# A change to a kernel

A Trainium2 kernel in Tile for eight cores. Each change is traced through the code before it is run; then its result is given, and at the end why.

## The inputs

From the reference program:

~~~python
D_MODEL = 1024
BATCH = 1
SEQ = 512
DEPTH = 2
N_A = DEPTH // 2
N_B = DEPTH - N_A
N_HEADS = 16
HEAD_DIM = D_MODEL // N_HEADS
D_FF = 2816
CONV_WIDTH = 31
Q_BLOCK = 128
RMS_EPS = 1e-6
LN_EPS = 1e-5
HALF_STEP = 0.5
kernel_name = "conformer_conv_stickbreaking_yoco"
_drawn_inputs = setup_float32
def setup_float32(seed: int = 0) -> dict:
    key = jax.random.key(0)
    ks = jax.random.split(key, 32)
    f32 = jnp.float32
    def w(k, shape, fan_in):
        return jax.random.normal(k, shape, f32) * (fan_in ** -0.5)
    def gain(k, shape):
        return 1.0 + 0.02 * jax.random.normal(k, shape, f32)
    def bias(k, shape):
        return 0.01 * jax.random.normal(k, shape, f32)
    D, F = D_MODEL, D_FF
    return {
        "x": jax.random.normal(ks[0], (BATCH, SEQ, D), f32),
        "ffn1_norm": gain(ks[1], (DEPTH, D)),
        "ffn1_w_gate": w(ks[2], (DEPTH, D, F), D),
        "ffn1_w_up": w(ks[3], (DEPTH, D, F), D),
        "ffn1_w_down": w(ks[4], (DEPTH, F, D), F),
        "mix_norm": gain(ks[5], (DEPTH, D)),
        "ffn2_norm": gain(ks[6], (DEPTH, D)),
        "ffn2_w_gate": w(ks[7], (DEPTH, D, F), D),
        "ffn2_w_up": w(ks[8], (DEPTH, D, F), D),
        "ffn2_w_down": w(ks[9], (DEPTH, F, D), F),
        "conv_w_pw1": w(ks[10], (N_A, D, 2 * D), D),
        "conv_b_pw1": bias(ks[11], (N_A, 2 * D)),
        "conv_w_dw": w(ks[12], (N_A, CONV_WIDTH, D), CONV_WIDTH),
        "conv_b_dw": bias(ks[13], (N_A, D)),
        "conv_ln_g": gain(ks[14], (N_A, D)),
        "conv_ln_b": bias(ks[15], (N_A, D)),
        "conv_w_pw2": w(ks[16], (N_A, D, D), D),
        "conv_b_pw2": bias(ks[17], (N_A, D)),
        "kv_norm": gain(ks[18], (D,)),
        "w_kv": w(ks[19], (D, 2 * D), D),
        "attn_w_q": w(ks[20], (N_B, D, D), D),
        "attn_w_o": w(ks[21], (N_B, D, D), D),
        "final_norm": gain(ks[22], (D,)),
    }
def setup_float32(seed=0):
    import zlib
    import numpy as np
    out = dict(_drawn_inputs(seed))
    spreads = {}
    factors = {'ffn1_norm': 4.834,
     'mix_norm': 4.086,
     'ffn2_norm': 5.833,
     'conv_b_pw1': 23.042,
     'conv_b_dw': 17.168,
     'conv_ln_g': 15.023,
     'conv_ln_b': 28.951,
     'conv_b_pw2': 20.68,
     'kv_norm': 17.689,
     'final_norm': 7.973}
    for name, (base, spread) in spreads.items():
        noise = np.random.default_rng([zlib.crc32(name.encode()), seed]).standard_normal(out[name].shape)
        drawn = base * np.exp(spread * noise) if base else spread * noise
        out[name] = __import__('jax').numpy.asarray(drawn.astype(out[name].dtype))
    for name, factor in factors.items():
        out[name] = (out[name] * factor).astype(out[name].dtype)
    return out
def setup_inputs():
    return {k: jnp.asarray(v).astype(jnp.bfloat16) for k, v in setup_float32(0).items()}
~~~

## The kernel

This version passes the check below.

~~~python
from concourse import mybir
import concourse.bass as bass
from concourse.masks import make_identity
W8 = ("core_a", "core_b", "hbm")
D = 1024
F = 352
HS = 1.0 / 16
G8 = [list(range(8))]
MT = [(0, 128), (128, 128), (256, 96)]
NP = 4
T = 512 // NP
STEP = 5.0
OT = T // 8
RMAGIC = 0x5F300000
RC2, RC1, RC0 = 0.4464016710382207, 3.111162578418036, 4.351400408252145
def input_shard_spec():
    s = {}
    for n in ("ffn1", "ffn2"):
        s[n + "_w_gate"] = (None, None, W8)
        s[n + "_w_up"] = (None, None, W8)
        s[n + "_w_down"] = (None, W8, None)
    s["conv_w_dw"] = (None, None, W8)
    s["conv_b_dw"] = (None, W8)
    s["conv_w_pw2"] = (None, None, W8)
    s["conv_b_pw2"] = (None, W8)
    s["attn_w_q"] = (None, None, W8)
    s["attn_w_o"] = (None, None, W8)
    return s
class Op:
    __slots__ = ("eng", "cost", "deps", "fn", "pool", "rel", "lat", "rank", "succ", "start", "end", "idx", "left", "bias", "off")
class Plan:
    def __init__(self, limits):
        self.ops, self.limits, self.off = [], limits, 0.0
    def add(self, eng, cost, deps, fn, pool=None, rel=(), lat=0.13, bias=0.0):
        o = Op()
        o.eng, o.cost, o.fn, o.lat, o.bias = eng, cost, fn, lat, bias
        o.rel = [r if isinstance(r, tuple) else (r, r.pool[0]) for r in rel]
        o.pool = pool.split() if pool else []
        o.deps = [d for d in deps if d is not None]
        o.succ, o.idx, o.off = [], len(self.ops), self.off
        self.ops.append(o)
        return o
    def order(self):
        for o in self.ops:
            for d in o.deps:
                d.succ.append(o)
        for o in reversed(self.ops):
            o.rank = o.bias + o.cost + max([o.lat + s.rank for s in o.succ], default=0.0)
            o.left = len(o.deps)
        free = {}
        alloc = {p: [] for p in self.limits}
        held = {}
        cand = [o for o in self.ops if o.left == 0]
        ready = {o.idx: 0.0 for o in cand}
        done = []
        while cand:
            best, bt = None, None
            ests = []
            for o in cand:
                e = max(ready[o.idx], free.get(o.eng, 0.0))
                for p in o.pool:
                    a = alloc[p]
                    k = len(a) - self.limits[p]
                    if k >= 0:
                        e = 1e9 if a[k] is None else max(e, a[k] + 0.13)
                if e >= 1e8:
                    continue
                ests.append((e, o))
            t0 = min(e for e, _ in ests)
            best = max((x for x in ests if x[0] <= t0 + 0.12), key=lambda x: (x[1].rank + x[1].off, -x[1].idx))
            e, o = best
            o.start, o.end = e, e + o.cost
            free[o.eng] = o.end
            for p in o.pool:
                held[o.idx, p] = len(alloc[p])
                alloc[p].append(None)
            for r, p in o.rel:
                alloc[p][held[r.idx, p]] = o.end
            cand.remove(o)
            done.append(o)
            for s in o.succ:
                s.left -= 1
                if s.left == 0:
                    ready[s.idx] = max(d.end + d.lat for d in s.deps)
                    cand.append(s)
        assert len(done) == len(self.ops)
        return sorted(done, key=lambda o: o.start)
def kernel(tc, ins, outs):
    nc = tc.nc
    bf = mybir.dt.bfloat16
    f32 = mybir.dt.float32
    fp = mybir.dt.float16
    i32 = mybir.dt.int32
    A = mybir.AluOpType
    AF = mybir.ActivationFunctionType
    SYNC = mybir.DependencyInfo(mybir.DependencyClass.Sync, mybir.DependencyReason.DATA)
    dve, act, pe, pool, sp = nc.vector, nc.scalar, nc.tensor, nc.gpsimd, nc.sync
    P = Plan({"mm": 4, "st": 2, "po": 2, "att": 3})
    R = range(NP)
    with (
        tc.sbuf_pool(name="w", bufs=1) as wp,
        tc.sbuf_pool(name="sb", bufs=1) as sb,
        tc.sbuf_pool(name="at", bufs=3) as ap_,
        tc.psum_pool(name="mm", bufs=4) as pmm,
        tc.psum_pool(name="st", bufs=2) as pst,
        tc.psum_pool(name="po", bufs=2) as ppo,
        tc.manual_schedule(),
    ):
        pid = sp.partition_id()
        last_pe = [None]
        def PE(cost, deps, fn, **kw):
            def go():
                last_pe[0] = fn()
            return P.add("PE", cost, deps, go, **kw)
        def DVE(cost, deps, fn, **kw):
            return P.add("DVE", cost, deps, fn, **kw)
        def ACT(cost, deps, fn, **kw):
            return P.add("ACT", cost, deps, fn, **kw)
        def POOL(cost, deps, fn, **kw):
            return P.add("POOL", cost, deps, fn, **kw)
        def pec(n, k):
            return k * max(n * 0.000513, 0.027)
        def ac(n):
            return 0.05 + n * 0.00084
        def dc(n):
            return 0.067 + n * 0.00104
        xt = wp.tile([NP * OT, D], bf, name="xt")
        vec0 = wp.tile([16, 128], bf, name="vec0")
        vec1 = wp.tile([106, 128], bf, name="vec1")
        vT0 = wp.tile([128, 16], f32, name="vT0")
        vT1 = wp.tile([128, 106], f32, name="vT1")
        ident = wp.tile([128, 128], bf, name="ident")
        ident16 = wp.tile([128, 128], fp, name="ident16")
        ones = wp.tile([128, 128], bf, name="ones")
        epsl = wp.tile([1, 128], f32, name="epsl")
        epsr = {e: wp.tile([1, OT], f32, name=f"epsr{i}") for i, e in enumerate((1e-6, 1e-5))}
        mneg = wp.tile([128, 128], bf, name="mneg")
        hbg = wp.tile([128, 1], f32, name="hbg")
        junk = wp.tile([128, 1], f32, name="junk")
        diag = wp.tile([128, 31, 128], bf, name="diag")
        xo = [wp.tile([128, 8, OT], f32, name=f"xo{q}") for q in R]
        hc = wp.tile([128, 30 + 512], fp, name="hc")
        kT = wp.tile([128, 512], fp, name="kT")
        vv = wp.tile([128, NP, 128], fp, name="vv")
        wpa = wp.tile([128, 8, 128], bf, name="wpa")
        wpg = wp.tile([128, 8, 128], bf, name="wpg")
        wp2 = wp.tile([128, 8, 128], bf, name="wp2")
        wk = wp.tile([128, 8, 128], bf, name="wk")
        wv = wp.tile([128, 8, 128], bf, name="wv")
        wq = wp.tile([128, 8, 128], bf, name="wq")
        wo = wp.tile([128, 8, 128], bf, name="wo")
        ags = [[wp.tile([128, 8, T * 8 // 8], fp, name=f"ag{q}_{i}") for i in range(3)] for q in R]
        rss = [[wp.tile([128, 8, T], fp, name=f"rs{q}_{i}") for i in range(2)] for q in R]
        a2s = [[wp.tile([128, 8, OT], fp, name=f"a2{q}_{i}") for i in range(3)] for q in R]
        fin = [wp.tile([128, 8, T], bf, name=f"fin{q}") for q in R]
        def consts():
            dve.memset(ones[:], 1.0)
            dve.memset(epsl[:], 1.0)
            for e in epsr:
                dve.memset(epsr[e][:], D * e)
            dve.memset(vec1[:], 0.0)
            dve.memset(hc[:, 0:30], 0.0)
            dve.memset(mneg[:], 0.0)
        o_c = DVE(0.5, [], consts)
        def load(cost, dst, src, eng=None, paced=True, lat=1.7, deps=()):
            def go():
                dma = (eng or sp).dma_start(out=dst, in_=src)
                if paced and last_pe[0] is not None:
                    tc.add_manual_dep(dma.ins, last_pe[0].ins.name, SYNC, reason="pace weight loads")
            return P.add("DMA", cost, deps, go, lat=lat)
        FW, FL = {}, {}
        for key, n, l in (("a0", "ffn1", 0), ("b0", "ffn2", 0), ("a1", "ffn1", 1), ("b1", "ffn2", 1)):
            FW[key] = (
                wp.tile([128, 8, F], bf, name=f"wg{key}"),
                wp.tile([128, 8, F], bf, name=f"wu{key}"),
                wp.tile([128, 3, D], bf, name=f"wd{key}"),
            )
        def ffn_loads(key, n, l):
            wg, wu, wd = FW[key]
            g = ins[n + "_w_gate"][l].rearrange("(c p) f -> p c f", p=128)
            u = ins[n + "_w_up"][l].rearrange("(c p) f -> p c f", p=128)
            d = ins[n + "_w_down"][l]
            og = [load(1.07, wg[:, c : c + 4, :], g[:, c : c + 4, :]) for c in (0, 4)]
            ou = [load(1.07, wu[:, c : c + 4, :], u[:, c : c + 4, :]) for c in (0, 4)]
            od = [load(0.78, wd[0:m, k, :], d[o : o + m, :]) for k, (o, m) in enumerate(MT)]
            FL[key] = (og, ou, od)
        l_x = []
        for q in R:
            l_x.append(
                load(0.1, xt[OT * q : OT * q + OT, :], ins["x"][0, bass.ds(pid * OT + T * q, OT), :], paced=False, lat=3.0)
            )
        l_v0 = load(0.03, vec0[:], ins["ffn1_norm"].rearrange("l (c f) -> (l c) f", f=128), eng=act, paced=False)
        ffn_loads("a0", "ffn1", 0)
        VC = {("ffn1_norm", 0): (vT0, 0), ("ffn1_norm", 1): (vT0, 8)}
        l_v1 = []
        row = 0
        def vload(rows, src, dst=None):
            nonlocal row
            dst = vec1[row : row + rows, :] if dst is None else dst
            l_v1.append(load(0.05, dst, src, paced=False, deps=[o_c]))
            row += rows
            return row - rows
        for n in ("mix_norm", "ffn2_norm"):
            r = vload(16, ins[n].rearrange("l (c f) -> (l c) f", f=128))
            VC[n, 0], VC[n, 1] = (vT1, r), (vT1, r + 8)
        for n in ("kv_norm", "final_norm"):
            VC[n] = (vT1, vload(8, ins[n].rearrange("(c f) -> c f", f=128)))
        for n in ("conv_ln_g", "conv_ln_b"):
            VC[n] = (vT1, vload(8, ins[n][0].rearrange("(c f) -> c f", f=128)))
        c_pw1 = vload(
            2,
            ins["conv_b_pw1"][0].rearrange("(w r f) -> w r f", w=2, r=8)[:, bass.ds(pid, 1), :],
            dst=vec1[row : row + 2, :].unsqueeze(1),
        )
        c_bdw = vload(1, ins["conv_b_dw"][:, :])
        c_bp2 = vload(1, ins["conv_b_pw2"][:, :])
        c_dw = vload(31, ins["conv_w_dw"][0])
        assert row <= 106
        w_pw1 = ins["conv_w_pw1"][0].rearrange("(c p) f -> p c f", p=128)
        l_pa = load(1.46, wpa[:], w_pw1[:, :, bass.ds(pid * 128, 128)])
        l_pg = load(1.46, wpg[:], w_pw1[:, :, bass.ds(pid * 128 + 1024, 128)])
        l_p2 = load(1.46, wp2[:], ins["conv_w_pw2"][0].rearrange("(c p) f -> p c f", p=128))
        ffn_loads("b0", "ffn2", 0)
        w_kv = ins["w_kv"].rearrange("(c p) f -> p c f", p=128)
        l_k = load(1.46, wk[:], w_kv[:, :, bass.ds(pid * 128, 128)])
        l_vw = load(1.46, wv[:], w_kv[:, :, bass.ds(pid * 128 + 1024, 128)])
        ffn_loads("a1", "ffn1", 1)
        l_q = load(1.46, wq[:], ins["attn_w_q"][0].rearrange("(c p) f -> p c f", p=128))
        l_o = load(1.46, wo[:], ins["attn_w_o"][0].rearrange("(c p) f -> p c f", p=128))
        ffn_loads("b1", "ffn2", 1)
        o_id = POOL(0.7, [], lambda: make_identity(nc, ident[:]))
        o_i16 = DVE(0.1, [o_id], lambda: dve.tensor_copy(ident16[:], ident[:]))
        o_tab = ACT(1.4, [o_c], lambda: act.activation(junk[:], ones[:, 0:1], AF.Silu), bias=100.0)
        o_neg = POOL(
            0.3,
            [o_c],
            lambda: pool.affine_select(
                out=mneg[:],
                in_=mneg[:],
                pattern=[[-1, 128]],
                compare_op=A.is_gt,
                fill=-1e30,
                base=0,
                channel_multiplier=1,
            ),
        )
        H = {}
        def tv(vec, vT, n, key):
            def go():
                H[key] = pst.tile([128, n], bf, name="st")
                return pe.transpose(H[key][:], vec[:], ident[0:n, 0:n])
            return go
        o_t0 = PE(0.1, [o_id, l_v0], tv(vec0, vT0, 16, "v0"), pool="st")
        o_v0 = DVE(0.1, [o_t0], lambda: dve.tensor_copy(vT0[:], H["v0"][:]), rel=[o_t0])
        o_t1 = PE(0.1, [o_id] + l_v1, tv(vec1, vT1, 106, "v1"), pool="st")
        o_v1 = DVE(0.2, [o_t1], lambda: dve.tensor_copy(vT1[:], H["v1"][:]), rel=[o_t1])
        o_hb = DVE(0.07, [o_v1], lambda: dve.tensor_scalar(hbg[:], vT1[:, c_pw1 + 1 : c_pw1 + 2], 0.5, None, A.mult))
        o_dg = []
        for k in range(31):
            def go(k=k):
                eng.tensor_scalar(diag[:, k, :], ident[:], vT1[:, c_dw + k : c_dw + k + 1], None, A.mult)
            eng = dve
            o_dg.append(DVE(0.16, [o_v1, o_id], go))
        def go():
            ps = H["x"] = pst.tile([128, 8, NP * OT], bf, name="st")
            for c in range(8):
                i = pe.transpose(ps[:, c, :], xt[:, c * 128 : c * 128 + 128], ident[0 : NP * OT, 0 : NP * OT])
            return i
        o_xt = PE(0.8, [o_id] + l_x, go, pool="st")
        o_x = []
        for q in R:
            def go(q=q):
                dve.tensor_copy(xo[q][:], H["x"][:, :, OT * q : OT * q + OT])
            o_x.append(DVE(0.2, [o_xt], go, rel=[o_xt] if q == NP - 1 else ()))
        NS = 72
        with tc.collective(
            replica_groups=G8,
            shared_outs=[t[:] for q in R for t in ags[q] + rss[q] + a2s[q] + [fin[q]]],
            sems=NS,
        ) as cc:
            sems = list(cc.sems)
            agn, rsn, a2n = [0] * NP, [0] * NP, [0] * NP
            def exchange(dst, srcf, wire, deps, **kw):
                def go():
                    s = sems.pop(0)
                    inc = cc.remote_dma_broadcast_einops(dst, srcf(), remote_sem=s, **kw)
                    cc.wait_inc(s, inc, acquire=[dst])
                o = POOL(0.06, deps, go, lat=0.35)
                return P.add("DMA", wire, [o], lambda: None, lat=0.25)
            def ring(bufs, cnt, q):
                b = bufs[q][cnt[q] % len(bufs[q])]
                cnt[q] += 1
                return b
            def allgather(q, srcf, deps):
                dst = ring(ags, agn, q)
                return dst, exchange(dst[:], srcf, 0.73, deps, repeat="R p f -> S p R f")
            def alltoall(q, srcf, deps):
                dst = ring(a2s, a2n, q)
                return dst, exchange(dst[:], srcf, 0.1, deps, rearrange="R p S f -> S p R f")
            def bc_t(ap):
                return ap.unsqueeze(1).to_broadcast([128, 8, OT])
            def gain(col):
                t, c = col
                return t[:, c : c + 8].unsqueeze(2).to_broadcast([128, 8, OT])
            def gdep(col):
                return o_v0 if col[0] is vT0 else o_v1
            def colsum(srcf, deps, key, eps=None):
                def go():
                    ps = H[key] = pst.tile([128, OT], f32, name="st")
                    src = srcf()
                    for c in range(8):
                        i = pe.matmul(
                            ps[:], lhsT=ones[:], rhs=src[:, c, :], start=(c == 0), stop=(c == 7 and eps is None)
                        )
                    if eps is not None:
                        i = pe.matmul(ps[:], lhsT=epsl[:], rhs=epsr[eps][:], start=False, stop=True)
                    return i
                return PE(0.3, deps + [o_c], go, pool="st")
            def rsqrt(key, o, q):
                def a():
                    H["y0", q] = sb.tile([128, OT], f32, name=f"y0{q}")
                    dve.tensor_scalar(
                        H["y0", q][:].bitcast(i32), H[key][:].bitcast(i32), -0.5, float(RMAGIC), A.mult, A.add
                    )
                def b():
                    H["yt", q] = sb.tile([128, OT], f32, name=f"yt{q}")
                    dve.tensor_tensor(H["yt", q][:], H["y0", q][:], H["y0", q][:], A.mult)
                def c():
                    dve.tensor_tensor(H["yt", q][:], H["yt", q][:], H[key][:], A.mult)
                def d():
                    H["yb", q] = sb.tile([128, OT], f32, name=f"yb{q}")
                    dve.scalar_tensor_tensor(H["yb", q][:], H["yt", q][:], RC1, H["yt", q][:], A.subtract, A.mult)
                def e():
                    t = H[key + "y"] = sb.tile([128, OT], f32, name=f"yy{q}")
                    dve.scalar_tensor_tensor(t[:], H["yb", q][:], RC0, H["y0", q][:], A.add, A.mult)
                p = o
                for i, f in enumerate((a, b, c, d, e)):
                    p = DVE(0.1, [p], f, rel=[o] if i == 2 else ())
                return p
            RK = RC2 * 32.0
            def rstd(q, o_xo, tag):
                def go():
                    H["sq", q] = sb.tile([128, 8, OT], bf, name=f"sq{q}")
                    act.activation(H["sq", q][:], xo[q][:], AF.Square)
                o = ACT(ac(T), [o_xo], go)
                o = colsum(lambda: H["sq", q], [o], tag, 1e-6)
                return rsqrt(tag, o, q)
            def scaled(q, tag, col, o_xo, o_y, dt=fp, nm="u"):
                def g():
                    H["xg", nm, q] = sb.tile([128, 8, OT], f32, name=f"xg{nm}{q}")
                    pool.tensor_tensor(H["xg", nm, q][:], xo[q][:], gain(col), A.mult)
                og = POOL(0.3, [o_xo, gdep(col)], g)
                def go():
                    H[nm, q] = sb.tile([128, 8, OT], dt, name=f"{nm}{q}")
                    dve.scalar_tensor_tensor(
                        H[nm, q][:], H["xg", nm, q][:], RK, bc_t(H[tag + "y"][:]), A.mult, A.mult
                    )
                return DVE(dc(T), [og, o_y], go)
            def flat(t):
                return t[:].rearrange("p c t -> p (c t)")
            def norm_gather(q, col, o_xo, tag):
                oy = rstd(q, o_xo, tag)
                ou = scaled(q, tag, col, o_xo, oy)
                dst, o = allgather(q, lambda: flat(H["u", q]), [ou])
                return dst[:].rearrange("p r (c t) -> p r c t", c=8), o
            def ffn(q, key, u, o_u):
                wg, wu, wd = FW[key]
                og, ou, od = FL[key]
                o_h = []
                for k, (o, m) in enumerate(MT):
                    def mm(half, w, k=k, o=o, m=m):
                        def go():
                            if half == 0:
                                H["gu", q, k] = pmm.tile([128, 2, T], f32, name="mm")
                            ps = H["gu", q, k]
                            for c in range(8):
                                i = pe.matmul(
                                    ps[0:m, half, :],
                                    lhsT=w[:, c, o : o + m],
                                    rhs=u[:, :, c, :],
                                    start=(c == 0),
                                    stop=(c == 7),
                                )
                            return i
                        return go
                    o_g = PE(pec(T, 8), [o_u] + og, mm(0, wg), pool="mm", lat=0.1)
                    o_p = PE(pec(T, 8), [o_u, o_g] + ou, mm(1, wu), lat=0.1)
                    def silu(k=k, m=m):
                        H["sg", q, k] = sb.tile([128, T], f32, name=f"sg{q}{k % 2}")
                        act.activation(H["sg", q, k][0:m, :], H["gu", q, k][0:m, 0, :], AF.Silu)
                    def mul(k=k, m=m):
                        if k == 0:
                            H["hT", q] = sb.tile([128, 3, T], fp, name=f"hT{q}")
                        dve.scalar_tensor_tensor(
                            H["hT", q][0:m, k, :],
                            H["sg", q, k][0:m, :],
                            HS,
                            H["gu", q, k][0:m, 1, :],
                            A.mult,
                            A.mult,
                        )
                    o_s = ACT(ac(T), [o_g], silu)
                    o_h.append(DVE(dc(T), [o_s, o_p] + o_h[-1:], mul, rel=[o_g]))
                ev = []
                for jp in range(2):
                    def down(jp=jp):
                        ps = H["dn", q, jp] = pmm.tile([128, 4, T], f32, name="mm")
                        for j4 in range(4):
                            j = 4 * jp + j4
                            for k, (o, m) in enumerate(MT):
                                i = pe.matmul(
                                    ps[:, j4, :],
                                    lhsT=wd[0:m, k, j * 128 : j * 128 + 128],
                                    rhs=H["hT", q][0:m, k, :],
                                    start=(k == 0),
                                    stop=(k == 2),
                                )
                        return i
                    o_d = PE(pec(T, 12), o_h + od, down, pool="mm", lat=0.1)
                    def evac(eng, lo, hi, jp=jp):
                        def go():
                            if ("snd", q, key) not in H:
                                H["snd", q, key] = sb.tile([128, 8, 8, OT], fp, name=f"send{q}")
                            dst = H["snd", q, key][:, :, 4 * jp + lo : 4 * jp + hi, :].rearrange("p s j t -> p j s t")
                            src = H["dn", q, jp][:, lo:hi, :].rearrange("p j (s t) -> p j s t", s=8)
                            if eng is act:
                                act.activation(dst, src, AF.Copy)
                            else:
                                dve.tensor_copy(dst, src)
                        return go
                    if jp == 0:
                        ev.append(ACT(ac(4 * T), [o_d], evac(act, 0, 4), rel=[o_d]))
                    else:
                        e0 = ACT(ac(2 * T), [o_d], evac(act, 0, 2))
                        ev += [e0, DVE(dc(2 * T), [o_d, e0], evac(dve, 2, 4), rel=[o_d])]
                        e0 = ev[-1]
                        e0.deps.remove(ev[-2])
                rb = ring(rss, rsn, q)
                o_rs = exchange(
                    rb[:],
                    lambda: H["snd", q, key][:].rearrange("p s j t -> p s (j t)"),
                    0.73,
                    ev,
                    rearrange="R p S f -> S p R f",
                )
                def f1():
                    H["l1", q] = sb.tile([128, 4, T], fp, name=f"l1{q}")
                    dve.tensor_tensor(H["l1", q][:], rb[:, 0:4, :], rb[:, 4:8, :], A.add)
                def f2():
                    H["l2", q] = sb.tile([128, 2, T], fp, name=f"l2{q}")
                    dve.tensor_tensor(H["l2", q][:], H["l1", q][:, 0:2, :], H["l1", q][:, 2:4, :], A.add)
                def f3(i):
                    def go():
                        xf = flat(xo[q])
                        dve.scalar_tensor_tensor(xf, H["l2", q][:, i, :], 0.5 / HS, xf, A.mult, A.add)
                    return go
                o = DVE(0.33, [o_rs], f1)
                o = DVE(0.2, [o], f2)
                o = DVE(dc(T), [o], f3(0))
                return DVE(dc(T), [o], f3(1))
            def proj(ps, w, u):
                for c in range(8):
                    i = pe.matmul(ps, lhsT=w[:, c, :], rhs=u(c), start=(c == 0), stop=(c == 7))
                return i
            o_hc = []
            def conv(q, o_xo):
                u, o_u = norm_gather(q, VC["mix_norm", 0], o_xo, f"m{q}")
                def pa():
                    H["cv", q] = pmm.tile([128, 2, T], f32, name="mm")
                    return proj(H["cv", q][:, 1, :], wpg, lambda c: u[:, :, c, :])
                def pb():
                    return proj(H["cv", q][:, 0, :], wpa, lambda c: u[:, :, c, :])
                o_g = PE(pec(T, 8), [o_u, l_pg], pa, pool="mm", lat=0.1)
                o_a = PE(pec(T, 8), [o_g, l_pa], pb, lat=0.1)
                def g1():
                    H["cg", q] = sb.tile([128, T], f32, name=f"sg{q}0")
                    act.activation(H["cg", q][:], H["cv", q][:, 1, :], AF.Tanh, bias=hbg[:], scale=0.5)
                def g2():
                    dve.tensor_scalar(H["cg", q][:], H["cg", q][:], 0.5, 0.5, A.mult, A.add)
                def g3():
                    dve.scalar_tensor_tensor(
                        hc[:, 30 + T * q : 30 + T * q + T],
                        H["cv", q][:, 0, :],
                        vT1[:, c_pw1 : c_pw1 + 1],
                        H["cg", q][:],
                        A.add,
                        A.mult,
                    )
                o = ACT(ac(T), [o_g, o_hb], g1)
                o = DVE(0.15, [o], g2)
                o = DVE(dc(T), [o, o_a, o_v1], g3, rel=[o_g])
                o_hc.append(o)
                def dw():
                    ps = H["dw", q] = pmm.tile([128, T], f32, name="mm")
                    for k in range(31):
                        i = pe.matmul(
                            ps[:],
                            lhsT=diag[:, k, :],
                            rhs=hc[:, T * q + k : T * q + k + T],
                            start=(k == 0),
                            stop=(k == 30),
                        )
                    return i
                o_d = PE(pec(T, 31), o_hc[-2:] + o_dg, dw, pool="mm", lat=0.1)
                def ev():
                    H["cs", q] = sb.tile([128, T], fp, name=f"cs{q}")
                    act.activation(H["cs", q][:], H["dw", q][:], AF.Identity, bias=vT1[:, c_bdw : c_bdw + 1])
                o = ACT(ac(T), [o_d], ev, rel=[o_d])
                cr, o_cr = alltoall(q, lambda: H["cs", q][:].rearrange("p (s t) -> p s t", s=8), [o])
                o_mu = colsum(lambda: cr, [o_cr], f"mu{q}")
                def l1():
                    H["nmu", q] = sb.tile([128, OT], f32, name=f"nmu{q}")
                    dve.tensor_scalar(H["nmu", q][:], H[f"mu{q}"][:], -1.0 / D, None, A.mult)
                def l2():
                    H["xc", q] = sb.tile([128, 8, OT], f32, name=f"xc{q}")
                    dve.tensor_tensor(H["xc", q][:], cr[:], bc_t(H["nmu", q][:]), A.add)
                def l3():
                    H["sq", q] = sb.tile([128, 8, OT], bf, name=f"sq{q}")
                    act.activation(H["sq", q][:], H["xc", q][:], AF.Square)
                def l4():
                    H["xl", q] = sb.tile([128, 8, OT], f32, name=f"xl{q}")
                    pool.tensor_tensor(H["xl", q][:], H["xc", q][:], gain(VC["conv_ln_g"]), A.mult)
                o = DVE(0.1, [o_mu], l1, rel=[o_mu])
                o_xc = DVE(dc(T), [o, o_cr], l2)
                o_sq = ACT(ac(T), [o_xc], l3)
                o_xl = POOL(0.3, [o_xc, o_v1], l4)
                o_s = colsum(lambda: H["sq", q], [o_sq], f"ls{q}", 1e-5)
                o_y = rsqrt(f"ls{q}", o_s, q)
                def l5():
                    dve.scalar_tensor_tensor(
                        H["xl", q][:], H["xl", q][:], RK, bc_t(H[f"ls{q}y"][:]), A.mult, A.mult
                    )
                def l6():
                    dve.tensor_tensor(H["xl", q][:], H["xl", q][:], gain(VC["conv_ln_b"]), A.add)
                def l7():
                    H["ca", q] = sb.tile([128, 8, OT], fp, name=f"ca{q}")
                    act.activation(H["ca", q][:], H["xl", q][:], AF.Silu)
                o = DVE(dc(T), [o_y, o_xl], l5)
                o = DVE(dc(T), [o], l6)
                o = ACT(ac(T), [o], l7)
                ca, o_ca = allgather(q, lambda: flat(H["ca", q]), [o])
                cav = ca[:].rearrange("p r (c t) -> p r c t", c=8)
                return out_proj(q, wp2, lambda c: cav[:, :, c, :], [o_ca, l_p2], o_xo, vT1[:, c_bp2 : c_bp2 + 1])
            def out_proj(q, w, rhs, deps, o_xo, bias):
                def mm():
                    H["op", q] = pmm.tile([128, T], f32, name="mm")
                    return proj(H["op", q][:], w, rhs)
                o_m = PE(pec(T, 8), deps, mm, pool="mm", lat=0.1)
                def ev():
                    t = H["oe", q] = sb.tile([128, T], fp, name=f"cs{q}")
                    if bias is None:
                        act.activation(t[:], H["op", q][:], AF.Copy)
                    else:
                        act.activation(t[:], H["op", q][:], AF.Identity, bias=bias)
                o = ACT(ac(T), [o_m], ev, rel=[o_m])
                d, o = alltoall(q, lambda: H["oe", q][:].rearrange("p (s t) -> p s t", s=8), [o])
                def add():
                    dve.tensor_tensor(xo[q][:], xo[q][:], d[:], A.add)
                return DVE(dc(T), [o, o_xo], add)
            o_kt, o_vv = [], []
            def kv(q, u, o_u):
                def mk():
                    H["kv", q] = pmm.tile([128, 2, T], f32, name="mm")
                    return proj(H["kv", q][:, 0, :], wk, lambda c: u[:, :, c, :])
                def mv():
                    return proj(H["kv", q][:, 1, :], wv, lambda c: u[:, :, c, :])
                o_k = PE(pec(T, 8), [o_u, l_k], mk, pool="mm", lat=0.1)
                o_v = PE(pec(T, 8), [o_k, l_vw], mv, lat=0.1)
                o1 = ACT(ac(T), [o_k], lambda: act.activation(kT[:, T * q : T * q + T], H["kv", q][:, 0, :], AF.Copy))
                o_kt.append(o1)
                def ev():
                    H["vt", q] = sb.tile([128, T], fp, name=f"vt{q}")
                    dve.tensor_copy(H["vt", q][:], H["kv", q][:, 1, :])
                o2 = DVE(dc(T), [o_v, o1], ev, rel=[o_k])
                def tr():
                    H["pv", q] = pst.tile([128, T], fp, name="st")
                    return pe.transpose(H["pv", q][:], H["vt", q][:], ident16[:])
                o3 = PE(0.07, [o2, o_i16], tr, pool="st", lat=0.1)
                o_vv.append(DVE(dc(T), [o3], lambda: dve.tensor_copy(vv[:, q, :], H["pv", q][:]), rel=[o3]))
            def attention(q, o_xo):
                u, o_u = norm_gather(q, VC["mix_norm", 1], o_xo, f"n{q}")
                n = (q + 1) * T
                nb = q + 1
                def mq():
                    H["qp", q] = pmm.tile([128, T], f32, name="mm")
                    return proj(H["qp", q][:], wq, lambda c: u[:, :, c, :])
                o_q = PE(pec(T, 8), [o_u, l_q], mq, pool="mm", lat=0.1)
                def eq():
                    H["qT", q] = sb.tile([128, T], fp, name=f"qT{q}")
                    act.activation(H["qT", q][:], H["qp", q][:], AF.Copy)
                o_q = ACT(ac(T), [o_q], eq, rel=[o_q])
                o_po = []
                for e in range(2):
                    pr = slice(64 * e, 64 * e + 64)
                    def mz(e=e, pr=pr):
                        pz = H["pz", q, e] = pmm.tile([128, 512], f32, name="mm")
                        if q:
                            pe.matmul(pz[:, 0 : n - T], lhsT=H["qT", q][pr, :], rhs=kT[pr, 0 : n - T], start=True, stop=True)
                        pe.matmul(pz[:, n - T : n], lhsT=H["qT", q][pr, :], rhs=kT[pr, n - T : n], start=True, stop=False)
                        return pe.matmul(pz[:, n - T : n], lhsT=ident[:], rhs=mneg[:], start=False, stop=True)
                    o_z = PE(pec(n, 1) + 0.07, [o_q, o_neg] + o_kt[: q + 1], mz, pool="mm att", lat=0.1)
                    def th(e=e):
                        H["th", q, e] = ap_.tile([128, 512], f32, name="th")
                        act.activation(H["th", q, e][:, 0:n], H["pz", q, e][:, 0:n], AF.Tanh, scale=0.0625)
                    def omb(e=e):
                        t = H["th", q, e]
                        dve.tensor_scalar(t[:, 0:n], t[:, 0:n], -0.5, 0.5, A.mult, A.add)
                    def scan(e=e):
                        c = H["P", q, e] = ap_.tile([128, 513], f32, name="P")
                        dve.memset(c[:, n : n + 1], 1.0)
                        rv = H["th", q, e][:, 0:n][:, ::-1]
                        dve.tensor_tensor_scan(c[:, 0:n][:, ::-1], rv, rv, 1.0, A.mult, A.bypass)
                    def sub(e=e):
                        c = H["P", q, e]
                        t = H["wt", q, e] = ap_.tile([128, 512], fp, name="wt")
                        dve.tensor_tensor(t[:, 0:n], c[:, 1 : n + 1], c[:, 0:n], A.subtract)
                    o = ACT(ac(n), [o_z], th, rel=[o_z])
                    o = DVE(0.067 + n * 0.0006, [o], omb)
                    o = DVE(0.1 + dc(n), [o], scan)
                    o = DVE(dc(n), [o], sub)
                    def tr(e=e):
                        pt = H["pt", q, e] = pmm.tile([128, 512], fp, name="mm")
                        for m in range(nb):
                            i = pe.transpose(
                                pt[:, T * m : T * m + T], H["wt", q, e][:, T * m : T * m + T], ident16[:]
                            )
                        return i
                    o_r = PE(pec(T, nb), [o], tr, pool="mm", lat=0.1)
                    def cp(e=e):
                        t = H["wT", q, e] = ap_.tile([128, 512], fp, name="wT")
                        act.activation(t[:, 0:n], H["pt", q, e][:, 0:n], AF.Copy)
                    o = ACT(ac(n), [o_r], cp, rel=[o_r])
                    def mo(e=e, pr=pr):
                        if e == 0:
                            H["po", q] = ppo.tile([128, T], f32, name="po")
                        for m in range(nb):
                            i = pe.matmul(
                                H["po", q][pr, :],
                                lhsT=vv[:, m, pr],
                                rhs=H["wT", q, e][:, T * m : T * m + T],
                                start=(m == 0),
                                stop=(m == nb - 1),
                            )
                        return i
                    o_po.append(
                        PE(pec(T, nb), [o] + o_vv[: q + 1] + o_po, mo, pool="po" if e == 0 else None, rel=[(o_z, "att")], lat=0.1)
                    )
                def ev():
                    H["os", q] = sb.tile([128, T], fp, name=f"os{q}")
                    act.activation(H["os", q][:], H["po", q][:], AF.Copy)
                o = ACT(ac(T), o_po, ev, rel=[o_po[0]])
                d, o = allgather(q, lambda: H["os", q][:], [o])
                return out_proj(q, wo, lambda c: d[:, c, :], [o, l_o], o_xo, None)
            def finish(q, o_xo):
                o_y = rstd(q, o_xo, f"f{q}")
                o_u = scaled(q, f"f{q}", VC["final_norm"], o_xo, o_y)
                def tr():
                    ps = H["ft", q] = pst.tile([128, 128], fp, name="st")
                    for g in range(4):
                        i = pe.transpose(
                            ps[32 * g : 32 * g + 32, :],
                            H["u", q][:, 2 * g : 2 * g + 2, :].rearrange("p c t -> p (c t)"),
                            ident16[:],
                        )
                    return i
                o_t = PE(0.3, [o_u, o_i16], tr, pool="st", lat=0.1)
                def cp():
                    H["fs", q] = sb.tile([128, 128], bf, name=f"fs{q}")
                    dve.tensor_copy(H["fs", q][:], H["ft", q][:])
                o = DVE(dc(T), [o_t], cp, rel=[o_t])
                o = exchange(fin[q][:], lambda: H["fs", q][:], 0.73, [o], repeat="R p f -> S p R f")
                def st():
                    dst = outs[0][0, T * q : T * q + T, :].rearrange("(r t) (c e) -> c t r e", r=8, c=8)
                    for c in range(8):
                        eng = sp if c % 2 == 0 else act
                        eng.dma_start(out=dst[c], in_=fin[q][OT * c : OT * c + OT, :, :])
                P.add("DMA", 1.5, [o], st, lat=2.0)
            st = list(o_x)
            for q in R:
                P.off = STEP * (NP - 1 - q)
                u, o_u = norm_gather(q, VC["ffn1_norm", 0], st[q], f"a{q}")
                st[q] = ffn(q, "a0", u, o_u)
            for q in R:
                P.off = STEP * (NP - 1 - q)
                st[q] = conv(q, st[q])
            for q in R:
                P.off = STEP * (NP - 1 - q)
                u, o_u = norm_gather(q, VC["ffn2_norm", 0], st[q], f"b{q}")
                st[q] = ffn(q, "b0", u, o_u)
            for q in R:
                P.off = STEP * (NP - 1 - q)
                oy = rstd(q, st[q], f"c{q}")
                ou = scaled(q, f"c{q}", VC["ffn1_norm", 1], st[q], oy)
                d1, o1 = allgather(q, lambda q=q: flat(H["u", q]), [ou])
                ou = scaled(q, f"c{q}", VC["kv_norm"], st[q], oy, nm="uk")
                d2, o2 = allgather(q, lambda q=q: flat(H["uk", q]), [ou])
                kv(q, d2[:].rearrange("p r (c t) -> p r c t", c=8), o2)
                st[q] = ffn(q, "a1", d1[:].rearrange("p r (c t) -> p r c t", c=8), o1)
            for q in R:
                P.off = STEP * (NP - 1 - q)
                st[q] = attention(q, st[q])
            for q in R:
                P.off = STEP * (NP - 1 - q)
                u, o_u = norm_gather(q, VC["ffn2_norm", 1], st[q], f"d{q}")
                st[q] = ffn(q, "b1", u, o_u)
            for q in R:
                P.off = STEP * (NP - 1 - q)
                finish(q, st[q])
            for o in P.order():
                o.fn()
            print('PLAN', max(o.end for o in P.ops))
~~~

## The check

Each version is built for the chip and then run in the instruction-level simulator with its race detector on. The run must end, and the outputs must be finite and agree with the reference within bounds. A version can fail by a data race, a semaphore race, a deadlock, NaN or inf, wrong values, a read of memory that it has not written, or a refusal by the build. The simulator fills memory that was never written with NaN and refuses most reads of bytes that still belong to an earlier tile. Tile gives a tile its slot at its first write; tiles of one tag take their slots in the order in which the code first writes them, while other ready work may be reordered; a deadlock over slots is found when the kernel is built.

## Change 1, to the kernel above

~~~diff
--- before.py
+++ after.py
@@ -185,10 +185,15 @@
             od = [load(0.78, wd[0:m, k, :], d[o : o + m, :]) for k, (o, m) in enumerate(MT)]
             FL[key] = (og, ou, od)
         l_x = []
-        for q in R:
-            l_x.append(
-                load(0.1, xt[OT * q : OT * q + OT, :], ins["x"][0, bass.ds(pid * OT + T * q, OT), :], paced=False, lat=3.0)
+        l_x.append(
+            load(
+                0.9,
+                xt[:].rearrange("(q o t) e -> q o t e", q=NP, o=1),
+                ins["x"][0].rearrange("(q r t) e -> q r t e", q=NP, r=8)[:, bass.ds(pid, 1), :, :],
+                paced=False,
+                lat=2.6,
             )
+        )
         l_v0 = load(0.03, vec0[:], ins["ffn1_norm"].rearrange("l (c f) -> (l c) f", f=128), eng=act, paced=False)
         ffn_loads("a0", "ffn1", 0)
         VC = {("ffn1_norm", 0): (vT0, 0), ("ffn1_norm", 1): (vT0, 8)}
~~~

### Trace

1. Only one hunk. Four loads into `xt[OT * q : OT * q + OT, :]` become one `load(0.9, ..., lat=2.6)`. The destination is `xt[:].rearrange("(q o t) e -> q o t e", q=NP, o=1)`. The source is `ins["x"][0].rearrange("(q r t) e -> q r t e", q=NP, r=8)[:, bass.ds(pid, 1), :, :]`. `l_x` goes from four entries to one. No PSUM bank, tag, explicit semaphore or tile size changes.

2. Shapes. T = 128, OT = 16, so `xt` is [64, 1024] bf16. The destination splits 64 into q=4, o=1, t=16, giving [4, 1, 16, 1024]. The source splits 512 rows into q=4, r=8, t=16, and the slice at `pid` leaves [4, 1, 16, 1024]. Both sides hold 65,536 elements of bf16, so no cast is asked of the sync queue.

3. Row mapping. The old source row was `pid * OT + T * q` + t = 16·pid + 128·q + t. The new flat row is q·(8·16) + pid·16 + t, the same number. For pid=3, the first row is q=0, t=0: row 48 into partition 0. A middle one is q=2, t=5: 256+48+5 = 309 into partition 37. For pid=7, the last is 384+112+15 = 511 into partition 63. The dynamic offset is at most 7·16 rows, in bounds.

4. Does any byte of `xt` lose its writer? Partition = 16q + t covers 0..63 once each by flat indexing. The only reader is `pe.transpose(ps[:, c, :], xt[:, c * 128 : c * 128 + 128], ident[0 : NP * OT, 0 : NP * OT])`, which reads all 64 partitions. One writer before it covers them all in this reading.

5. Is the destination pattern legal for a DMA? As written, dim 0 steps 16 rows and dim 2 steps one row. The Trainium skill, page "DMA: Bandwidth & Descriptors", warns that an SBUF-side pattern whose non-leading dim steps whole partitions builds and runs but mis-addresses on the chip: the partition comes from dim 0 only. Taken literally, only partitions 0, 16, 32 and 48 would move, and t=1..15 would run along the row past its 2 KiB into neighbouring tiles, leaving most of `xt` unwritten.

6. Does the pattern have to remain in that form? The example of the warning is `(k p) f -> p k f`, whose order prevents a merge. Here the order is kept: q's step (16 rows) equals t's count times t's step (16 × 1 row), and o has size 1. The pattern is therefore exactly one partition dim of 64 rows and 1024 elements, an identity view of `xt[:]`. The source keeps q and t separate, with steps of 128 and 1 rows. Whether both sides are collapsed independently, or the instruction carries the four-dim form, is not decided in the printed code. With flat indexing or with a collapse the data land correctly; with the literal dim-0 rule they do not. This stays the one open risk.

7. Ordering. `o_xt = PE(0.8, [o_id] + l_x, go, pool="st")` concatenates a list, so one entry is valid. The actual wait between DMA and transpose comes from tile tracking on `xt`, as before. One completion now replaces four, and the access covers the whole tile. No other instruction writes `xt`.

8. Plan effects. `cost` and `lat` enter only `Plan.order`. The four loads cost 0.4 in total with latency 3.0; the new one costs 0.9 with 2.6, so the transpose is planned within about 0.1 of its old time, and the other DMA loads shift slightly. Pool releases stay with `o_xt` (held until the q=3 copy through `rel=[o_xt] if q == NP - 1`). The order is still topological and respects the limits "mm", "st", "po" and "att". `paced=False` adds no manual dependency, so no cycle with a PE instruction appears.

9. Descriptor limits: 64 rows of 2 KiB are far below 65,535 per engine. `pid` comes from `sp.partition_id()` and the DMA is issued on `sp`, where the value lives. `vec0`, loaded on `act`, is untouched.

10. Weighing: shapes, row numbers, dependencies and scheduling all close. The riskiest new access is the partition-split destination; the line that closes it is `"(q o t) e -> q o t e"` with o=1, an order-preserving view equal to 64 consecutive partitions. Should the literal rule be applied instead, the transpose would meet unwritten rows of `xt`. The forecast leans to a pass, with that reservation.

Verdict before the run: it passes the check (chance of passing: 62 in 100).

### Result

The version read memory that it had not written, or went out of bounds.

~~~text
concourse.bass_interp.WorkerFailure: Worker process crashed during simulation: 2 (exit code 1), 3 (exit code 1), 4 (exit code 1), 5 (exit code 1), 6 (exit code 1), 7 (exit code 1), 8 (exit code 1)
Worker 2 raised ValueError: xt_116: access pattern [[16384, 4], [1, 16384]] at element offset 0, with 2-byte elements, spans bytes [0, 32768) of each partition, counted from the tensor's first byte there, but the tensor's bytes there are [0, 2048). On trn2 a run past the end does not wrap into the next partition: it lands on whatever is allocated after the tensor in the same one. Keep the access inside the tensor, or allocate one tensor that covers the whole range
(The other workers' errors are in this exception's `raised`, and on stderr.)
~~~

## Trying a fix

Step 5 found this fault. In worker 2's message, `[[16384, 4], [1, 16384]]` on `xt_116` is `q=NP` stepping 16 rows of 1024 elements, then one run to byte 32768 beyond 2048. The single load needs a uniform 128-partition destination, with `q` in the free dimension.

~~~diff
--- before.py
+++ after.py
@@ -125,5 +125,5 @@
         def dc(n):
             return 0.067 + n * 0.00104
-        xt = wp.tile([NP * OT, D], bf, name="xt")
+        xt = wp.tile([128, NP, 128], bf, name="xt")
         vec0 = wp.tile([16, 128], bf, name="vec0")
         vec1 = wp.tile([106, 128], bf, name="vec1")
@@ -189,6 +189,8 @@
             load(
                 0.9,
-                xt[:].rearrange("(q o t) e -> q o t e", q=NP, o=1),
-                ins["x"][0].rearrange("(q r t) e -> q r t e", q=NP, r=8)[:, bass.ds(pid, 1), :, :],
+                xt[:].unsqueeze(1),
+                ins["x"][0]
+                .rearrange("n (c f) -> (n c) f", f=128)
+                .rearrange("(q r p) f -> p r q f", q=NP, r=8)[:, bass.ds(pid, 1), :, :],
                 paced=False,
                 lat=2.6,
@@ -268,7 +270,7 @@
             o_dg.append(DVE(0.16, [o_v1, o_id], go))
         def go():
-            ps = H["x"] = pst.tile([128, 8, NP * OT], bf, name="st")
-            for c in range(8):
-                i = pe.transpose(ps[:, c, :], xt[:, c * 128 : c * 128 + 128], ident[0 : NP * OT, 0 : NP * OT])
+            ps = H["x"] = pst.tile([128, NP, 128], bf, name="st")
+            for q in R:
+                i = pe.transpose(ps[:, q, :], xt[:, q, :], ident[:])
             return i
         o_xt = PE(0.8, [o_id] + l_x, go, pool="st")
@@ -276,5 +278,5 @@
         for q in R:
             def go(q=q):
-                dve.tensor_copy(xo[q][:], H["x"][:, :, OT * q : OT * q + OT])
+                dve.tensor_copy(xo[q][:], H["x"][:, q, :].rearrange("p (t c) -> p c t", c=8))
             o_x.append(DVE(0.2, [o_xt], go, rel=[o_xt] if q == NP - 1 else ()))
         NS = 72
~~~

Partition 8t+c now receives chunk c of token t for each `q`, because rows and 128-column chunks form one uniform step of 128 elements. Four full transposes yield columns (t c), and the copy restores c, t order. `xt` shrinks to 1 KiB per partition and the PSUM tile stays 1 KiB. The remaining risk is how the four-dimensional views lower; `conv_b_pw1` already uses the same dynamic middle slice and `unsqueeze(1)`, so a pass is likely. Chance of passing: 88 in 100.

The patched version passed the check.

The run confirms that the 128-partition destination loads `xt` correctly in the simulator; the patched version was not run on a chip. The patch cures the fault and keeps the single load. It gives up the 64 runs of 2048 bytes for 512 of 256 bytes. The cause's "needs a uniform 128-partition destination" is too strong: dim 0 must reach every partition that is filled and the later dims must stay inside each partition's row, and 16 partitions with `q` in the free dimension would satisfy that too.

## Why change 1 failed

The rule is that of the Trainium skill's page "DMA: Bandwidth & Descriptors": on an SBUF operand dim 0 alone selects the partition. Before the change each load took `xt[OT * q : OT * q + OT, :]`, whose dim 0 is 16 partitions one row apart.

On the chip the load would go wrong too (not run): that page reports such DMAs building and running. Each addressed partition would take 30720 bytes past `xt`, and 60 rows would stay unloaded.

The trace in hindsight. Step 6 went wrong. Step 5 had already derived the failing reading, and step 6 set it aside because "The pattern is therefore exactly one partition dim of 64 rows". The assumption was that contiguity in flat row numbers lets q and t become one partition dim. Nothing in the printed code does that: the rearrange itself splits them, with q leading, and an unchanged order of names is no exception to the rule. The recorded pattern merged t with e instead, while q stayed in dim 0.

Steps 3 and 4 rest on the same flat reading: "partition 37" and "covers 0..63 once each" do not hold for this destination. Step 9's "64 rows of 2 KiB" is, on the SBUF side, four runs of 32 KiB as recorded. Step 7's "the access covers the whole tile" is false for the same reason: inside `xt` the access reaches the four rows in partitions 0, 16, 32 and 48 and no others. Step 10 called o=1 the closing line, although a size-1 axis moves nothing. The row numbers on the DRAM side in step 3 and the planning times in step 8 (3.4 against 3.5) are right. The patched version puts t and the column chunk in one uniform partition dim, so that no such merge has to be assumed.

To carry over. When several row-block DMAs are folded into one, write out the SBUF side as [step, count] and check that every partition is reached by dim 0 and that the later dims stay within the tile's bytes per partition; an order-preserving split of the partition axis is no exception.
